# A change to a kernel

A Trainium2 kernel in raw Bass. Each change is traced through the code before it is run; then its result is given, and at the end why.

## The inputs

From the reference program:

~~~python
D_MODEL = 1024
BATCH = 1
SEQ = 256
DEPTH = 2
GRID_W = 64
CTX_LEN = 256
N_EVEN = (DEPTH + 1) // 2
N_ODD = DEPTH // 2
N_MOD = 6
NORM_EPS = 1e-6
ROPE_BASE = 10000.0
Q_BLOCK = 128
NEG_INF = -1e30
A_GROUPS = 4
A_GROUP_DIM = 128
A_WIDTH = A_GROUPS * A_GROUP_DIM
CHUNK = 128
B_HEADS = 4
B_HEAD_DIM = 64
B_WIDTH = B_HEADS * 2 * B_HEAD_DIM
EVEN_IN = 2 * A_WIDTH + 3 * B_WIDTH
C_HEADS = 8
C_HEAD_DIM = 64
C_WIDTH = C_HEADS * C_HEAD_DIM
WIN_H = 8
WIN_W = 16
D_HEADS = 4
D_NOPE = 64
D_ROPE = 32
D_VDIM = 128
Q_LORA = 256
KV_LORA = 128
D_WIDTH = D_HEADS * D_VDIM
ODD_IN = 3 * C_WIDTH + Q_LORA + KV_LORA + D_ROPE
MIX_WIDTH = A_WIDTH + B_WIDTH
D_FF = 2816
N_EXPERTS = 8
TOP_K = 2
D_FF_EXPERT = 3584
kernel_name = 'hybrid_diffusion_trunk'
~~~

The reference program's inputs, by name, type and shape:

~~~text
x: float32 [1, 256, 1024]
c: float32 [1, 1024]
ctx: float32 [1, 256, 1024]
c_ctx: float32 [1024]
w_mod: float32 [2, 1024, 6144]
b_mod: float32 [2, 6144]
norm_g: float32 [2, 4, 1024]
ev_w_in: float32 [1, 1024, 2560]
ev_w_out: float32 [1, 1024, 1024]
sgu_w: float32 [1, 4, 128, 128]
sgu_b: float32 [1, 4, 128]
sgu_g: float32 [1, 512]
diff_lq1: float32 [1, 64]
diff_lk1: float32 [1, 64]
diff_lq2: float32 [1, 64]
diff_lk2: float32 [1, 64]
diff_subln_g: float32 [1, 128]
ffn_w1: float32 [1, 1024, 2816]
ffn_w3: float32 [1, 1024, 2816]
ffn_w2: float32 [1, 2816, 1024]
od_w_in: float32 [1, 1024, 1952]
od_w_out: float32 [1, 1024, 1024]
na_rpb: float32 [1, 8, 15, 31]
mla_gq: float32 [1, 256]
mla_w_uq: float32 [1, 256, 384]
mla_gkv: float32 [1, 128]
mla_w_ukv: float32 [1, 128, 768]
router_w: float32 [1, 1024, 8]
moe_w1: float32 [1, 8, 1024, 3584]
moe_w3: float32 [1, 8, 1024, 3584]
moe_w2: float32 [1, 8, 3584, 1024]
~~~

## The kernel

This version passes the check below. Parts that the changes do not touch are left out, as marked.

~~~python
import math
import numpy as np
import concourse.bass as bass
from concourse import mybir
from contextlib import ExitStack
F32 = mybir.dt.float32
F32R = mybir.dt.float32r
I32 = mybir.dt.int32
U32 = mybir.dt.uint32
ALU = mybir.AluOpType
ACT = mybir.ActivationFunctionType
AX = mybir.AxisListType.X
P = 128
D = 1024
KT = D // P
CTX = 256
TOK = 512
SEQ = 256
TT = TOK // P
# ... lines 20 to 30 left out
NE = 8
# ... lines 32 to 34 left out
NRAW = 6
NSPLIT = 2
NSP_E = 3
# ... lines 38 to 42 left out
V_NG, V_C, V_GQ, V_GKV, V_SUB, V_SG, V_ALL = 0, 64, 80, 82, 83, 84, 88
# ... lines 44 to 76 left out
def weight_units(w):
# ... lines 78 to 81 left out
    units = [("direct", "sgu", [(0, (4, P), w["sgu_w"][0].rearrange("g p q -> p g q"))])]
# ... lines 83 to 102 left out
def expert_order():
    order = [("a", 0), ("b", 0)]
    for j in range(1, JE):
        order += [("a", j), ("b", j), ("d", j - 1)]
# ... lines 107 to 112 stand in the diff
        def sb(name, shape, dt=F32):
            return ctx.enter_context(nc.sbuf_tensor(name, shape, dt))
        sems = {}
        def S(name):
            if name not in sems:
                sems[name] = ctx.enter_context(nc.semaphore(name))
            return sems[name]
# ... lines 120 to 122 left out
        X = sb("residual", [P, KT, TOK])
        HH = sb("h_high", [P, KT, TOK], F32R)
        HL = sb("h_low", [P, KT, TOK], F32R)
        Y = sb("y", [P, KT, TOK])
        CON = sb("constants", [P, C_ALL])
# ... lines 128 to 130 left out
        VC = sb("vector_cols", [P, V_ALL])
# ... lines 132 to 134 left out
        MT = sb("mod_tiles", [64, 2, P])
        MOD = sb("modulation", [P, 2, 48, 2])
        VEC = sb("affine", [P, 2, 4, KT, 2])
        SM = sb("small", [P, 64])
        OVS = ExitStack()
# ... lines 140 to 146 stand in the diff
        PS = [ctx.enter_context(nc.psum_tensor(f"bank{i}", [P, 512], F32)) for i in range(8)]
        ident, ones = CON[:, C_ID:C_ID + P], CON[:, C_ONE:C_ONE + P]
# ... lines 149 to 155 left out
        QK, V, U = ov(0, 4096, 8, 512), ov(4096, 2048, 4, 512), ov(6144, 2048, 4, 512)
        SV, OUN = ov(8192, 2048, 4, 512), ov(10240, 2048, 4, 512)
        WST, SBB = Y[:, 7, :], Y[:, 6, :]
        PB = Y[:, 0:4, :]
        PT = Y[:, 4:6, :]
        QC, KC, VCT = ov(0, 1024, 4, 256), ov(1024, 2048, 4, 512), ov(3072, 2048, 4, 512)
# ... lines 162 to 166 left out
        YACC = Y[:, :, 0:256]
        HTH = HH[:, 0:4, :].rearrange("p (t f) n -> p t (f n)", t=2)
        HTL = HL[:, 0:4, :].rearrange("p (t f) n -> p t (f n)", t=2)
        YG, GE, SIL = X[:, 0:4, 0:256], X[:, 4:6, 0:256], X[:, 6:8, 0:256]
        RT = ov(10752, 512)
        OUTT = ov(4096, 2048, 2, 1024)
        UNITS = weight_units(w)
        need, count = [], [0] * NRAW
        release, ns, nd = [], 0, 0
        split_at, direct_at = [], []
        of = {}
# ... lines 178 to 205 left out
        def raw_of(r):
            return RAW[:, r % NRAW, :]
# ... lines 208 to 212 left out
        def item_used(b, e, i):
            return S("e_slots"), e * NU + (b * NE * NU + NSP_E + 2 * i + 2)
        def halves(c0):
            return [(0, 0, 256), (1, 256, 512)] if c0 == 0 else [(1, 0, 256)]
        def norm(name, nt, src, width, dim, ready, scratch=(SQ, RS)):
# ... lines 218 to 222 left out
        N = {
            "n0": norm("n0", KT, xs(0), TOK, D, ("x_in", lambda t: t + 1)),
            "n1": norm("n1", KT, ys(0), TOK, D, ("y_evac0", lambda t: t + 1)),
            "n2": norm("n2", KT, xs(0), TOK, D, ("n1_res", lambda t: t + 1)),
            "n3": norm("n3", KT, ys(0), TOK, D, ("ffn_evac", lambda t: KT)),
            "n4": norm("n4", KT, xs(0), TOK, D, ("n3_res", lambda t: t + 1)),
# ... lines 229 to 239 left out
        tiles = 0
# ... lines 241 to 245 left out
        def act_square(act, n, t):
            act.wait_ge(S(n["ready"][0]), n["ready"][1](t))
            if t >= 2:
                act.wait_ge(S("squares_used"), n["tiles_before"] + t - 1)
            act.activation(n["sq"][:, t % 2, :n["width"]], n["src"](t), ACT.Square).then_inc(S("squares"), 1)
# ... lines 251 to 257 left out
        def pe_sum(pe, n, t):
            pe.wait_ge(S("squares"), n["tiles_before"] + t + 1)
            pe.matmul(PS[6][:, :n["width"]], ones, n["sq"][:, t % 2, :n["width"]],
                      start=(t == 0), stop=(t == n["nt"] - 1)).then_inc(S("squares_used"), 1)
# ... lines 262 to 269 left out
        def dve_rstd(dve, n):
            dve.wait_ge(*norm_root(n["name"]))
            r = n["rs"][:, :n["width"]]
            link(dve, dve.reciprocal(r, r))
# ... lines 274 to 280 left out
                dve.tensor_tensor(TMP[:, t % 2, :wd], n["src"](t), RS[:, :wd], ALU.mult)\
# ... lines 282 to 310 left out
                dve.tensor_tensor(TMP[:, t % 2, :wd], n["src"](t), RS[:, :wd], ALU.mult)\
# ... lines 312 to 336 left out
            def to(s):
                while at[0] <= min(s, ns - 1):
                    one(eng, at[0])
                    at[0] += 1
# ... lines 341 to 347 left out
        def unit_used(s):
            if s in of["down"]:
                return S("gk_used"), 2 * of["down"].index(s) + 2
            return S("bank_full"), full_after[s]
# ... lines 352 to 374 left out
        def pe_mod(pe, s):
            i = mod_index[s]
            if i % 2 == 0 and i >= 2:
                pe.wait_ge(S("mod_rows"), i // 2)
            pe.wait_ge(S("split_low_done"), s + 1)
            o = PS[7][:, 256 * (i % 2):256 * (i % 2) + 256]
            for k in range(KT):
                for half in (SPH, SPL):
                    last = pe.matmul(o, SCR[:, 4 * k:4 * k + P], half[:, s % NSPLIT, 256 * k:256 * k + 256],
                                     start=(k == 0 and half is SPH), stop=(k == KT - 1 and half is SPL))
            last.then_inc(S("bank_full"), 1)
        def act_mod(act, s):
            i = mod_index[s]
            if i % 2 == 0:
# ... lines 389 to 408 stand in the diff
            l, m0 = t // 3, 16 * (t % 3)
            dve.wait_ge(S("mod_full"), t + 1)
            dve.tensor_tensor(MOD[:, l, m0:m0 + 16, :], PS[6][:, 0:32].rearrange("p (m v) -> p m v", v=2),
                              BM[:, 48 * l + m0:48 * l + m0 + 16].rearrange("p (m o) -> p m o", o=1)
                              .to_broadcast([P, 16, 2]), ALU.add).then_inc(S("mod_evac"), 1)
# ... lines 414 to 419 left out
        for h in range(4):
            for qb in range(4):
                nk = 2 if qb < 2 else 4
                att0.append(dict(
                    q=[QK[64 * m:64 * m + 64, h, P * qb:P * qb + P] for m in range(2)],
                    k=[QK[64 * m:64 * m + 64, 4 + h, 0:P * nk] for m in range(2)],
                    nk=nk, scale=1.0 / math.sqrt(64), bias=None, v=[V[:, kt, P * h:P * h + P] for kt in range(nk)],
                    o=slice(0, P), dst=(h, P * qb)))
        att1 = []
        for h in range(8):
            for qb in range(2):
                p0 = 64 * (h % 2)
                att1.append(dict(
                    q=[QC[p0:p0 + 64, h // 2, P * qb:P * qb + P]], k=[KC[p0:p0 + 64, h // 2, :]],
                    nk=4, scale=1.0 / math.sqrt(64), bias=(h, qb), v=[VCT[:, kt, 64 * h:64 * h + 64] for kt in range(4)],
                    o=slice(p0, p0 + 64), dst=(h // 2, 256 + P * qb)))
        for h in range(4):
            for qb in range(2):
                att1.append(dict(
                    q=[QD[0:96, h, P * qb:P * qb + P]], k=[KD[0:96, h, :]],
# ... lines 440 to 457 stand in the diff
                    if i >= 2:
                        pe.wait_ge(S(f"pt{a}"), i - 1)
                    for kt in range(u["nk"]):
                        last = pe.transpose(PS[4][:, P * kt:P * kt + P], PB[:, 2 * ((i - 1) % 2), P * kt:P * kt + P],
                                            ident)
                    last.then_inc(S(f"ptrans{a}"), 1)
                if i >= 2:
                    u = units[i - 2]
                    pe.wait_ge(S(f"pt{a}"), i - 1)
                    if i >= 3:
                        pe.wait_ge(S(f"o_evac{a}"), i - 2)
                    for kt in range(u["nk"]):
                        last = pe.matmul(PS[5][u["o"], :P], u["v"][kt], PT[:, i % 2, P * kt:P * kt + P],
                                         start=(kt == 0), stop=(kt == u["nk"] - 1))
                    last.then_inc(S(f"o{a}"), 1)
        def act_attention(act, a, units):
            for i in range(len(units) + 2):
                if i < len(units):
# ... lines 476 to 480 left out
                    for m in range(len(u["q"])):
                        src = PB[:, 2 * (i % 2), :n] if u["bias"] else PS[2 * (i % 2) + m][:, :n]
# ... lines 483 to 499 left out
        def dve_attention(dve, a, units):
            for i in range(len(units) + 2):
# ... lines 502 to 543 left out
                if i >= 2:
# ... lines 545 to 549 left out
                    else:
                        dve.wait_ge(S("o_high"), i - 1)
# ... lines 552 to 576 stand in the diff
# ... lines 577 to 644 left out
        def _(pool):
            pool.dma_start(Y[:, 0:4, :].rearrange("p (t f) n -> p t (f n)", t=2),
                           w["ctx"][0].rearrange("(t p) d -> p t d", p=P)).then_inc(S("tokens_in"), 16)
            pool.dma_start(Y[:, 4:8, :].rearrange("p (t f) n -> p t (f n)", t=2),
                           w["x"][0].rearrange("(t p) d -> p t d", p=P)).then_inc(S("tokens_in"), 16)
            for i, k in enumerate(("diff_lq1", "diff_lk1", "diff_lq2", "diff_lk2")):
# ... lines 651 to 662 stand in the diff
# ... lines 663 to 678 left out
        def _(act):
# ... lines 680 to 683 left out
            act.activation(SC[:, :, 1], VC[:, V_C + 8:V_C + 16], ACT.Silu).then_inc(S("silu_c"), 1)
# ... lines 685 to 688 left out
            to = upto(act, act_split)
            to(0)
            act.wait_ge(S("lam_dots"), 1)
# ... lines 692 to 700 stand in the diff
            for g, s in run("ev"):
                to(g + 1)
                if s is None:
                    act_mod(act, g)
                    continue
                for j in range(2):
                    act.wait_ge(*bank_full(g, j))
                    b = PS[j]
                    if s < 2:
                        act.activation(U[:, 2 * s + j, :], b[:, :], ACT.Gelu_apprx_tanh).then_inc(S("ev_evac"), 1)
                    elif s < 4:
                        dst = SV[:, 2 * j:2 * j + 2, 256 * (s - 2):256 * (s - 1)]
                        act.activation(dst, b[:, :].rearrange("p (t n) -> p t n", t=2), ACT.Gelu_apprx_tanh)\
                           .then_inc(S("ev_evac"), 1)
                    elif s < 8:
                        act.activation(QK[:, 2 * (s - 4) + j, :], b[:, :], ACT.Copy).then_inc(S("ev_evac"), 1)
                    else:
                        dst = V[:, 2 * j:2 * j + 2, 256 * (s - 8):256 * (s - 7)]
                        act.activation(dst, b[:, :].rearrange("p (t n) -> p t n", t=2), ACT.Copy)\
                           .then_inc(S("ev_evac"), 1)
                if s == 4:
# ... lines 722 to 727 stand in the diff
# ... lines 728 to 825 left out
            for i in range(4):
                act.wait_ge(S("htok_full"), i + 1)
                t, f = i // 2, i % 2
                act.activation(HTH[:, t, 512 * f:512 * f + 512], PS[i][:, :], ACT.Copy).then_inc(S("htok_high"), 1)
            act.wait_ge(S("top_diff"), 1)
            act.activation(RT[:, 64:66], RT[:, 66:68], ACT.Exp).then_inc(S("top_exp"), 1)
            def experts(b):
# ... lines 833 to 847 stand in the diff
                    for i, (kind, j) in enumerate(ORDER):
                        for u in (2 * i, 2 * i + 1):
                            act.wait_ge(S(f"eraw{u % NRAW}"), e * (16 * NU // NRAW)
                                        + (16 * (NE * NU // NRAW) * b + 16 * (u // NRAW + 1)))
# ... lines 852 to 857 stand in the diff
                            act.wait_ge(*item_used(b, e, i - 1))
# ... lines 859 to 863 left out
                        if kind == "d" and j == JE - 2:
# ... lines 865 to 875 stand in the diff
# ... lines 876 to 883 left out
        def _(dve):
# ... lines 885 to 899 left out
            link(dve, dve.tensor_tensor(SM[:, 6:7], SM[:, 5:6], SM[:, 4:5], ALU.subtract))
# ... lines 901 to 925 stand in the diff
                        last = dve.bn_stats(Y[:, 5, 8 * t:8 * t + 6], SV[:, t, :])
                    link(dve, last)
                    for t in range(TT):
# ... lines 929 to 932 left out
                if s == 5:
                    dve.wait_ge(S("sgu_std"), 1)
                    link(dve, dve.reciprocal(SM[:, 40:44], SM[:, 36:40]))
                    for t in range(TT):
                        last = dve.tensor_scalar(SV[:, t, :], SV[:, t, :], Y[:, 5, 64 + 2 * t:65 + 2 * t],
                                                 SM[:, 40 + t:41 + t], ALU.subtract, ALU.mult)
                    last.then_inc(S("sgu_v"), 1)
            dve_mod_third(dve, 2)
# ... lines 941 to 962 stand in the diff
# ... lines 963 to 1014 left out
                    last = dve.scalar_tensor_tensor(n["src"](t), n["src"](t), VC[:, gain + t:gain + t + 1],
                                                    n["rs"][:, :n["width"]], ALU.mult, ALU.mult)
# ... lines 1017 to 1027 left out
            dve.wait_ge(S("n5_res"), KT)
# ... lines 1029 to 1033 left out
            EXP, DIF, G1, G2 = RT[:, 64:66], RT[:, 66:68], RT[:, 68:70], RT[:, 70:72]
            SEL = RT[:, 80:96].rearrange("p (t e) -> p t e", t=2)
            GATE = RT[:, 96:112].rearrange("p (t e) -> p t e", t=2)
# ... lines 1037 to 1043 stand in the diff
                last = dve.max(MX[:, t, :], LG[:, t, :])
# ... lines 1045 to 1048 left out
            dve.tensor_tensor(DIF, MX[:, :, 1], MX[:, :, 0], ALU.subtract).then_inc(S("top_diff"), 1)
# ... lines 1050 to 1074 left out
            link(dve, dve.scalar_tensor_tensor(POS, PS[5][:, 0:16].rearrange("p (t e) -> p t e", t=2), 1.0, SEL,
                                          ALU.add, ALU.mult))
            link(dve, dve.tensor_scalar(POS, POS, -1.0, None, ALU.add))
# ... lines 1078 to 1083 stand in the diff
                if b:
                    dve.tensor_scalar(POS, POS, -float(CAP), None, ALU.add).then_inc(S("later_slots"), 1)
                    dve.wait_ge(S("later_slots"), 1)
                for t in range(2):
                    for e in range(NE):
                        dve.tensor_scalar(MP[:, t, e, :], CON[:, C_IOTA:C_IOTA + P], POS[:, t, e:e + 1], None,
                                          ALU.is_equal)
# ... lines 1091 to 1101 stand in the diff
                    dve.wait_ge(S("gt_high"), e * JE + (JE * NE * b + j + 1))
                    dve.tensor_tensor(GTL[:, j % 2, :], PS[6][:, :], GTH[:, j % 2, :].bitcast(F32), ALU.subtract)\
# ... lines 1104 to 1106 left out
                with dve.Fori(0, NE) as e:
                    for i, (kind, j) in enumerate(ORDER):
                        for u in (2 * i, 2 * i + 1):
                            dve.wait_ge(S("e_high"), e * NU + (g0 + u + 1))
                            hi, lo = esplit(u)
# ... lines 1112 to 1118 stand in the diff
                        if kind == "b":
                            dve.wait_ge(*item_used(b, e, i - 1))
# ... lines 1121 to 1123 left out
                            dve.tensor_tensor(GE, PS[2 * (j % 2) + 1][:, :].rearrange("p (a n) -> p a n", a=2), SIL,
                                              ALU.mult).then_inc(S("ge_free"), 1)
                        if kind == "d" and j == JE - 2:
# ... lines 1127 to 1152 stand in the diff
            dve_residual(dve, N["n7"], 1, 1, 256)
        @block.tensor
        def _(pe):
            pe.wait_ge(S("consts_in"), 16)
            pe.wait_ge(S("rows_in"), 8 * 16)
# ... lines 1158 to 1181 stand in the diff
                if s is None:
                    pe_mod(pe, g)
# ... lines 1184 to 1205 stand in the diff
                if h >= 1:
# ... lines 1207 to 1320 left out
            pe.sem_inc(S("e_slots"), NSP_E)
            pe.wait_ge(S("ident_r"), 1)
            def experts(b):
# ... lines 1324 to 1330 stand in the diff
                                         start=(t == 0), stop=(t == 1))
# ... lines 1332 to 1338 left out
                def dispatch(e, r):
                    for f in range(4):
                        n = 0
                        for t in range(2):
                            for half in (HTH, HTL):
# ... lines 1344 to 1357 stand in the diff
                    for q in range(2):
                        u = 2 * i + q
                        pe.wait_ge(S("e_low"), e * NU + (g0 + u + 1))
# ... lines 1361 to 1369 left out
                def turn(e, j):
# ... lines 1371 to 1374 left out
                    for k in range(4):
                        src = g[:, k // 2, P * (k % 2):P * (k % 2) + P]
                        last = pe.transpose(PS[6][:, P * k:P * k + P], src, ident)
                    last.then_inc(S("gt_full"), 1)
                def down(e, i, j):
                    pe.wait_ge(S("gt_low"), e * JE + (JE * NE * b + j + 1))
                    for q in range(2):
                        u = 2 * i + q
                        pe.wait_ge(S("e_low"), e * NU + (g0 + u + 1))
                        hi, lo = esplit(u)
                        for k in range(2):
                            kk = 2 * q + k
                            gs = slice(P * kk, P * kk + P)
                            for c in range(2):
                                a = slice(D * k + 512 * c, D * k + 512 * c + 512)
                                last = three(pe, PS[4 + c][:, :], GTH[:, j % 2, gs], GTL[:, j % 2, gs], hi[:, a],
                                             lo[:, a], j == 0 and kk == 0, j == JE - 1 and kk == 3)
# ... lines 1392 to 1404 stand in the diff
                            up(e, i, "b", j).then_inc(S("e_slots"), 1)
                        elif j < JE - 1:
                            down(e, i, j).then_inc(S("e_slots"), 1)
# ... lines 1408 to 1430 stand in the diff
            with pe.If(more > 0):
                experts(1)
            pe_sums(pe, N["n7"])
            for i in range(4):
                pe.wait_ge(S("n7_res"), 4 * (i % 2) + 4)
                for k in range(4):
                    src = X[:, 4 * (i % 2) + k, CTX + P * (i // 2):CTX + P * (i // 2) + P]
# ... lines 1438 to 1458 left out
~~~

## The check

Each version is built for the chip and then run in the instruction-level simulator with its race detector on. The run must end, and the outputs must be finite and agree with the reference within bounds. A version can fail by a data race, a semaphore race, a deadlock, NaN or inf, wrong values, a read of memory that it has not written, or a refusal by the build. The simulator fills memory that was never written with NaN and refuses most reads of bytes that still belong to an earlier tile.

## Change 1, to the kernel above

~~~diff
--- before.py
+++ after.py
@@ -107,6 +107,8 @@
     return order + [("d", JE - 1)]
 ORDER = expert_order()
 NU = 2 * len(ORDER)
+XBANK = (7, 2)
+CBANK = (6, 7, 2, 3)
 def trunk(nc, w, out):
     ctx = ExitStack()
     with ctx:
@@ -140,7 +142,7 @@
         OV = OVS.enter_context(nc.sbuf_tensor("overlay", [P, 12288], F32))
         OVS.close()
         MP = sb("expert_onehot", [P, 2, NE + 1, CAP], F32R)
-        MPT = sb("expert_onehot_t", [P, NE, SEQ], F32R)
+        MPT = sb("expert_onehot_t", [P, NE + 1, SEQ], F32R)
         XEH, XEL = sb("xe_high", [P, KT, CAP], F32R), sb("xe_low", [P, KT, CAP], F32R)
         GTH, GTL = sb("gt_high", [P, 2, 512], F32R), sb("gt_low", [P, 2, 512], F32R)
         YEH, YEL = sb("ye_high", [P, D], F32R), sb("ye_low", [P, D], F32R)
@@ -389,20 +391,27 @@
                 return
             n = i // 2
             act.wait_ge(*unit_used(s))
-            if n >= 2:
-                act.wait_ge(S(f"mod_moved{n % 2}"), 64 * (n // 2))
+            if n >= 6:
+                act.wait_ge(S(f"mod_moved{n % 2}"), 64 * ((n - 4) // 2))
+            elif n >= 2:
+                act.wait_ge(S(f"first_moved{n % 2}"), 64 * (n // 2))
             act.activation(MROW[32 * (n % 2):32 * (n % 2) + 4, :], PS[7][0:4, :], ACT.Copy).then_inc(S("mod_rows"), 1)
-        def pool_mod(pool, n):
-            pool.wait_ge(S("mod_rows"), n + 1)
+            if n < 4:
+                move_rows(act, n, f"first_moved{n % 2}")
+        def move_rows(eng, n, moved):
+            eng.wait_ge(S("mod_rows"), n + 1)
             if n >= 8 and n % 4 == 0:
-                pool.wait_ge(S("mod_full"), n // 4 - 1)
+                eng.wait_ge(S("mod_full"), n // 4 - 1)
             for r in range(4):
-                pool.dma_start(MT[16 * r + 4 * (n % 4):16 * r + 4 * (n % 4) + 4, (n // 4) % 2, :],
+                eng.dma_start(MT[16 * r + 4 * (n % 4):16 * r + 4 * (n % 4) + 4, (n // 4) % 2, :],
                                MROW[32 * (n % 2) + r:32 * (n % 2) + r + 1, :].rearrange("r (m c) -> r m c", m=4))\
-                    .then_inc(S(f"mod_moved{n % 2}"), 16)
+                    .then_inc(S(moved), 16)
         def pe_mod_third(pe, t):
             for b in range(2):
-                pe.wait_ge(S(f"mod_moved{b}"), 64 * 2 * (t + 1))
+                if t == 0:
+                    pe.wait_ge(S(f"first_moved{b}"), 64 * 2)
+                else:
+                    pe.wait_ge(S(f"mod_moved{b}"), 64 * 2 * t)
             pe.matmul(PS[6][:, 0:32], MT[0:64, t % 2, :], CON[0:64, C_SEL:C_SEL + 32],
                       start=True, stop=True).then_inc(S("mod_full"), 1)
         def dve_mod_third(dve, t):
@@ -440,18 +449,19 @@
                     nk=4, scale=1.0 / math.sqrt(96), bias=None, v=[VD[:, kt, P * h:P * h + P] for kt in range(4)],
                     o=slice(0, P), dst=(4 + h, 256 + P * qb)))
         NB_ = len(att1) - 8
-        def pe_attention(pe, a, units, between=None):
+        def pe_attention(pe, a, units):
+            def scores(i):
+                u = units[i]
+                if i >= 2:
+                    pe.wait_ge(S(f"exp{a}"), i - 1)
+                for m in range(len(u["q"])):
+                    last = pe.matmul(PS[2 * (i % 2) + m][:, :P * u["nk"]], u["q"][m], u["k"][m],
+                                     start=True, stop=True)
+                last.then_inc(S(f"scores{a}"), 1)
+            scores(0)
             for i in range(len(units) + 2):
-                if i < len(units):
-                    u = units[i]
-                    if i >= 2:
-                        pe.wait_ge(S(f"exp{a}"), i - 1)
-                    for m in range(len(u["q"])):
-                        last = pe.matmul(PS[2 * (i % 2) + m][:, :P * u["nk"]], u["q"][m], u["k"][m],
-                                         start=True, stop=True)
-                    last.then_inc(S(f"scores{a}"), 1)
-                if between is not None:
-                    between(i)
+                if i + 1 < len(units):
+                    scores(i + 1)
                 if 1 <= i <= len(units):
                     u = units[i - 1]
                     pe.wait_ge(S(f"prob{a}"), i)
@@ -552,25 +562,46 @@
                         dve.tensor_tensor(HL[u["o"], t, c:c + P], PS[5][u["o"], :P],
                                           HH[u["o"], t, c:c + P].bitcast(F32), ALU.subtract)\
                            .then_inc(S("o_evac1"), 1)
+        def pe_sgu(pe, g):
+            if g >= 2:
+                pe.wait_ge(S("sgu_mixed"), g - 1)
+            for t in range(TT):
+                last = pe.matmul(PS[2 + g % 2][:, P * t:P * t + P], SV[:, t, P * g:P * g + P], WST[:, P * g:P * g + P],
+                                 start=True, stop=True)
+            last.then_inc(S("sgu_full"), 1)
+        def dve_sgu(dve, g):
+            t1 = Y[:, 4 + g % 2, :]
+            dve.wait_ge(S("sgu_full"), g + 1)
+            if g >= 2:
+                dve.wait_ge(S("sgu_out"), g - 1)
+            bias = SBB[:, P * g:P * g + P].rearrange("p (o n) -> p o n", o=1).to_broadcast([P, TT, P])
+            dve.scalar_tensor_tensor(t1.rearrange("p (t n) -> p t n", t=TT),
+                                     PS[2 + g % 2][:, :].rearrange("p (t n) -> p t n", t=TT),
+                                     VC[:, V_SG + g:V_SG + g + 1], bias, ALU.mult, ALU.add)\
+               .then_inc(S("sgu_mixed"), 1)
+            dve.wait_ge(S("sgu_mixed"), g + 1)
+            dve.tensor_tensor(U[:, g, :], t1, U[:, g, :], ALU.mult).then_inc(S("sgu_out"), 1)
         def ropes(l):
             if l == 0:
                 return [(QK[:, t, CTX:TOK], CON[:, C_R0:C_R0 + P], TAB[:, 0, :], TAB[:, 1, :]) for t in range(8)]
             r, c, s = CON[0:96, C_R1:C_R1 + 96], TAB[0:96, 2, :], TAB[0:96, 3, :]
             return [(QD[0:96, h, :], r, c, s) for h in range(4)] + [(KD[0:96, h, CTX:TOK], r, c, s) for h in range(4)]
-        def pe_rope(pe, l, ready):
-            for i, (x, r, c, s) in enumerate(ropes(l)):
+        def pe_rope(pe, l, ready, tiles=range(8)):
+            for i in tiles:
+                x, r, c, s = ropes(l)[i]
                 pe.wait_ge(*ready(i))
                 if i >= 2:
                     pe.wait_ge(S(f"rot_sin{l}"), i - 1)
-                pe.matmul(PS[2 + i % 2][0:x.shape[0], :SEQ], r, x, start=True, stop=True).then_inc(S(f"rot{l}"), 1)
-        def dve_rope(dve, l):
-            for i, (x, r, c, s) in enumerate(ropes(l)):
+                pe.matmul(PS[4 + i % 2][0:x.shape[0], :SEQ], r, x, start=True, stop=True).then_inc(S(f"rot{l}"), 1)
+        def dve_rope(dve, l, tiles=range(8)):
+            for i in tiles:
+                x, r, c, s = ropes(l)[i]
                 n = x.shape[0]
                 t1, t2 = Y[0:n, i % 2, 0:256], Y[0:n, i % 2, 256:512]
                 dve.wait_ge(S(f"rot{l}"), i + 1)
                 if i >= 2:
                     dve.wait_ge(S(f"roped{l}"), i - 1)
-                dve.tensor_tensor(t1, PS[2 + i % 2][0:n, :SEQ], s, ALU.mult).then_inc(S(f"rot_sin{l}"), 1)
+                dve.tensor_tensor(t1, PS[4 + i % 2][0:n, :SEQ], s, ALU.mult).then_inc(S(f"rot_sin{l}"), 1)
                 link(dve, dve.tensor_tensor(t2, x, c, ALU.mult))
                 dve.wait_ge(S(f"rot_sin{l}"), i + 1)
                 dve.tensor_tensor(x, t1, t2, ALU.add).then_inc(S(f"roped{l}"), 1)
@@ -651,12 +682,10 @@
                 pool.dma_start(OV[:, 256 + 64 * i:320 + 64 * i], bass.AP(w[k].tensor, 0, [[0, P], [1, 64]]))\
                     .then_inc(S("lambda_in"), 16)
             pool.dma_start(TAB[:, :, :].rearrange("p a b -> p (a b)"), w["angles"]).then_inc(S("angles_in"), 16)
-            for n in range(4):
-                pool_mod(pool, n)
             pool.wait_ge(S("x_in"), KT)
             pool.dma_start(SBB, bass.AP(w["sgu_b"].tensor, 0, [[0, P], [1, 512]])).then_inc(S("sgu_b_in"), 16)
             for n in range(4, 24):
-                pool_mod(pool, n)
+                move_rows(pool, n, f"mod_moved{n % 2}")
             pool.wait_ge(S("n4_hl"), KT)
             for i in range(NB_):
                 h, qb = att1[i]["bias"]
@@ -692,9 +721,9 @@
             act.activation(SM[:, 4:6], SM[:, 2:4], ACT.Exp).then_inc(S("lam_exp"), 1)
             act.wait_ge(S("eps"), 1)
             for s in range(8):
+                act_square(act, N["n0"], s)
                 to(s + 1)
                 act_mod(act, s)
-                act_square(act, N["n0"], s)
             act_root(act, N["n0"])
             act.wait_ge(S("affine"), 1)
             act_modulate(act, N["n0"], 0, 0, 0)
@@ -722,6 +751,7 @@
                     act.wait_ge(S("sgu_var"), 1)
                     act.activation(SM[:, 36:40], SM[:, 32:40].rearrange("p (t c) -> p t c", c=2)[:, :, 1] if False
                                    else SM[:, 28:32], ACT.Sqrt, bias=SM[:, 0:1]).then_inc(S("sgu_std"), 1)
+            act.wait_ge(*unit_used(of["ev"][-1]))
             for g in range(4):
                 act.wait_ge(S("sgu_out"), g + 1)
                 act.activation(HH[:, g, :], U[:, g, :], ACT.Copy).then_inc(S("sgu_high"), 1)
@@ -833,15 +863,20 @@
                 g0 = b * NE * NU
                 for i in range(4):
                     act.wait_ge(S("pt_full"), 4 * b + i + 1)
-                    act.activation(MPT[:, 2 * i:2 * i + 2, :], PS[i][:, :].rearrange("p (e n) -> p e n", e=2),
+                    act.activation(MPT[:, 2 * i + 1:2 * i + 3, :], PS[i][:, :].rearrange("p (e n) -> p e n", e=2),
                                    ACT.Copy).then_inc(S("mpt_done"), 1)
                 def xe_high(e, r):
                     act.wait_ge(S("xe_full"), e * 2 + (2 * (NE + 1) * b + r + 1))
-                    act.activation(XEH[:, 4 * r:4 * r + 4, :], PS[7][:, :].rearrange("p (f n) -> p f n", f=4),
+                    act.activation(XEH[:, 4 * r:4 * r + 4, :], PS[XBANK[r]][:, :].rearrange("p (f n) -> p f n", f=4),
                                    ACT.Copy).then_inc(S("xe_high"), 1)
                 def gt_high(e, j):
                     act.wait_ge(S("gt_full"), e * JE + (JE * NE * b + j + 1))
                     act.activation(GTH[:, j % 2, :], PS[6][:, :], ACT.Copy).then_inc(S("gt_high"), 1)
+                def ye_high(e):
+                    for c in range(2):
+                        act.wait_ge(S("yg"), e * 2 + (2 * (NE + 1) * b + c + 1))
+                        act.activation(YEH[:, 512 * c:512 * c + 512], YG[:, 2 * c:2 * c + 2, :], ACT.Copy)\
+                           .then_inc(S("ye_high"), 1)
                 xe_high(0, 0)
                 xe_high(0, 1)
                 with act.Fori(0, NE) as e:
@@ -852,6 +887,7 @@
                             act.wait_ge(S("e_slots"), e * NU + (g0 + u + 1))
                             act.activation(esplit(u)[0], RAW[:, u % NRAW, :], ACT.Copy).then_inc(S("e_high"), 1)
                         if i == 0:
+                            ye_high(e)
                             continue
                         kind, j = ORDER[i - 1]
                         if kind == "a":
@@ -865,11 +901,7 @@
                             xe_high(e + 1, 0)
                             gt_high(e, JE - 1)
                             xe_high(e + 1, 1)
-                    for c in range(2):
-                        act.wait_ge(S("yg"), e * 2 + (2 * NE * b + c + 1))
-                        act.activation(YEH[:, 512 * c:512 * c + 512],
-                                       YG[:, 2 * c:2 * c + 2, :].rearrange("p a n -> p a n") if False else
-                                       YG[:, 2 * c:2 * c + 2, :], ACT.Copy).then_inc(S("ye_high"), 1)
+                ye_high(NE)
             experts(0)
             more = act.value_load(SM[0:1, 60:61].bitcast(I32))
             with act.If(more > 0):
@@ -901,25 +933,34 @@
             link(dve, dve.tensor_scalar(SM[:, 1:2], SM[:, 6:7], -LAM_INIT, None, ALU.add))
             dve.wait_ge(S("cols_done"), 2)
             link(dve, dve.tensor_scalar(SM[:, 24:25], VC[:, V_SUB:V_SUB + 1], 1.0 - LAM_INIT, None, ALU.mult))
-            for f in range(KT):
-                dve.wait_ge(S("x_full"), f + 1)
-                dve.tensor_copy(X[:, f, :], PS[f % 2][:, :]).then_inc(S("x_in"), 1)
-            dve.wait_ge(S("direct_used"), 1)
-            dve.tensor_copy(WST, PS[2][:, :]).then_inc(S("wst"), 1)
             dve.wait_ge(S("silu_high"), 1)
             scr = SCR[:, 0:4 * KT].rearrange("p (k c) -> p k c", c=4)
             dve.tensor_tensor(scr[:, :, 2:4], SC[:, :, :], scr[:, :, 0:2].bitcast(F32), ALU.subtract)\
                .then_inc(S("silu_low"), 1)
             to = upto(dve, dve_split)
-            to(8)
+            for f in range(KT):
+                dve.wait_ge(S("x_full"), f + 1)
+                dve.tensor_copy(X[:, f, :], PS[f % 2][:, :]).then_inc(S("x_in"), 1)
+                to(f)
+            to(KT)
+            dve.wait_ge(S("direct_used"), 1)
+            dve.wait_ge(S("x_in"), KT)
+            dve.tensor_copy(WST, PS[2][:, :]).then_inc(S("wst"), 1)
+            dve_rstd(dve, N["n0"])
             dve_mod_third(dve, 0)
             dve_affine(dve, 0, 0, 1.0, 8).then_inc(S("affine"), 1)
-            dve_rstd(dve, N["n0"])
             dve_modulate(dve, N["n0"], 0)
             for g, s in run("ev"):
                 to(g + 1)
                 if s == 6:
                     dve_mod_third(dve, 1)
+                    dve.wait_ge(S("sgu_b_in"), 16)
+                if s in (6, 7):
+                    dve_sgu(dve, 2 * s - 12)
+                    dve_sgu(dve, 2 * s - 11)
+                if s in (8, 9):
+                    dve.wait_ge(S("angles_in"), 16)
+                    dve_rope(dve, 0, range(4 * s - 32, 4 * s - 28))
                 if s == 4:
                     dve.wait_ge(S("ev_evac"), 8)
                     for t in range(TT):
@@ -941,22 +982,8 @@
             dve_affine(dve, 0, 1, 0.0, 16)
             dve_affine(dve, 0, 2, 1.0, 32)
             dve_affine(dve, 0, 3, 0.0, 40).then_inc(S("affine"), 1)
-            dve.wait_ge(S("angles_in"), 16)
-            dve_rope(dve, 0)
-            dve.wait_ge(S("sgu_b_in"), 16)
             dve.wait_ge(*unit_used(of["ev"][-1]))
             for g in range(4):
-                t1 = Y[:, 4 + g % 2, :]
-                dve.wait_ge(S("sgu_full"), g + 1)
-                if g >= 2:
-                    dve.wait_ge(S("sgu_out"), g - 1)
-                bias = SBB[:, P * g:P * g + P].rearrange("p (o n) -> p o n", o=1).to_broadcast([P, TT, P])
-                dve.scalar_tensor_tensor(t1.rearrange("p (t n) -> p t n", t=TT),
-                                         PS[g % 2][:, :].rearrange("p (t n) -> p t n", t=TT),
-                                         VC[:, V_SG + g:V_SG + g + 1], bias, ALU.mult, ALU.add)\
-                   .then_inc(S("sgu_mixed"), 1)
-                dve.wait_ge(S("sgu_mixed"), g + 1)
-                dve.tensor_tensor(U[:, g, :], t1, U[:, g, :], ALU.mult).then_inc(S("sgu_out"), 1)
                 dve.wait_ge(S("sgu_high"), g + 1)
                 dve.tensor_tensor(HL[:, g, :], U[:, g, :], HH[:, g, :].bitcast(F32), ALU.subtract)\
                    .then_inc(S("mix0"), 1)
@@ -1037,7 +1064,7 @@
             T1 = RT[:, 112:128].rearrange("p (t e) -> p t e", t=2)
             T2 = RT[:, 128:144].rearrange("p (t e) -> p t e", t=2)
             POS = RT[:, 144:160].rearrange("p (t e) -> p t e", t=2)
-            CNT, GSL = RT[:, 160:168], RT[:, 176:184]
+            CNT, GSL = RT[:, 160:168], RT[:, 176:185]
             dve.wait_ge(S("direct_used"), len(direct_at))
             link(dve, dve.tensor_copy(LG, PS[4][:, 0:16].rearrange("p (t e) -> p t e", t=2)))
             for t in range(2):
@@ -1078,6 +1105,8 @@
             link(dve, dve.tensor_reduce(SM[:, 56:57], PS[5][:, 16:24], AX, ALU.max))
             link(dve, dve.tensor_scalar(SM[:, 57:58], SM[:, 56:57], float(CAP), None, ALU.is_gt))
             dve.tensor_copy(SM[:, 60:61].bitcast(I32), SM[:, 57:58]).then_inc(S("flag_ready"), 1)
+            dve.memset(GSL[:, 0:1], 0.0)
+            dve.memset(MPT[:, 0, :].bitcast(F32), 0.0)
             link(dve, dve.memset(YACC, 0.0))
             def experts(b):
                 g0 = b * NE * NU
@@ -1091,11 +1120,34 @@
                     last = dve.tensor_scalar(MP[:, t, NE, :], CON[:, C_IOTA:C_IOTA + P], 0.0, None, ALU.mult)
                 last.then_inc(S("onehot"), 1)
                 dve.wait_ge(S("gslot_full"), b + 1)
-                dve.tensor_copy(GSL, PS[5][:, 32:40]).then_inc(S("gslot"), 1)
+                dve.tensor_copy(GSL[:, 1:NE + 1], PS[5][:, 32:40]).then_inc(S("gslot"), 1)
                 dve.wait_ge(S("gslot"), b + 1)
+                if b == 0:
+                    for c in range(2):
+                        dve.memset(PS[4 + c][:, :], 0.0).then_inc(S("y_clear"), 1)
+                    dve.wait_ge(S("y_clear"), 2)
+                def gated(e):
+                    dve.wait_ge(S("e_slots"), e * NU + (g0 + NSP_E))
+                    for c in range(2):
+                        dve.tensor_scalar(YG[:, 2 * c:2 * c + 2, :],
+                                          PS[4 + c][:, :].rearrange("p (a n) -> p a n", a=2),
+                                          GSL[:, e:e + 1] if isinstance(e, int) else GSL[:, bass.ds(e, 1)], None,
+                                          ALU.mult).then_inc(S("yg"), 1)
+                    for c in range(2):
+                        dve.wait_ge(S("ye_high"), e * 2 + (2 * (NE + 1) * b + c + 1))
+                        ysl = slice(512 * c, 512 * c + 512)
+                        dve.tensor_tensor(YEL[:, ysl].rearrange("p (a n) -> p a n", a=2), YG[:, 2 * c:2 * c + 2, :],
+                                          YEH[:, ysl].bitcast(F32).rearrange("p (a n) -> p a n", a=2), ALU.subtract)\
+                           .then_inc(S("ye_low"), 1)
+                def gather(e):
+                    for r in range(4):
+                        dve.wait_ge(S("comb_full"), e * 4 + (4 * (NE + 1) * b + r + 1))
+                        acc = YACC[:, 2 * r:2 * r + 2, :]
+                        dve.tensor_tensor(acc, PS[CBANK[r]][:, :].rearrange("p (f n) -> p f n", f=2), acc, ALU.add)\
+                           .then_inc(S("comb_done"), 1)
                 def xe_low(e, r):
                     dve.wait_ge(S("xe_high"), e * 2 + (2 * (NE + 1) * b + r + 1))
-                    dve.tensor_tensor(XEL[:, 4 * r:4 * r + 4, :], PS[7][:, :].rearrange("p (f n) -> p f n", f=4),
+                    dve.tensor_tensor(XEL[:, 4 * r:4 * r + 4, :], PS[XBANK[r]][:, :].rearrange("p (f n) -> p f n", f=4),
                                       XEH[:, 4 * r:4 * r + 4, :].bitcast(F32), ALU.subtract)\
                        .then_inc(S("xe_low"), 1)
                 def gt_low(e, j):
@@ -1112,7 +1164,10 @@
                             dve.tensor_tensor(lo, RAW[:, u % NRAW, :], hi.bitcast(F32), ALU.subtract)\
                                .then_inc(S("e_low"), 1)
                         if i == 0:
+                            gated(e)
                             continue
+                        if i == 1:
+                            gather(e)
                         kind, j = ORDER[i - 1]
                         if kind == "a" and j >= 1:
                             gt_low(e, j - 1)
@@ -1127,26 +1182,12 @@
                             xe_low(e + 1, 0)
                             gt_low(e, JE - 1)
                             xe_low(e + 1, 1)
-                    dve.wait_ge(*item_used(b, e, len(ORDER) - 1))
-                    for c in range(2):
-                        dve.tensor_scalar(YG[:, 2 * c:2 * c + 2, :],
-                                          PS[4 + c][:, :].rearrange("p (a n) -> p a n", a=2),
-                                          GSL[:, bass.ds(e, 1)], None, ALU.mult).then_inc(S("yg"), 1)
-                    for c in range(2):
-                        dve.wait_ge(S("ye_high"), e * 2 + (2 * NE * b + c + 1))
-                        ysl = slice(512 * c, 512 * c + 512)
-                        dve.tensor_tensor(YEL[:, ysl].rearrange("p (a n) -> p a n", a=2), YG[:, 2 * c:2 * c + 2, :],
-                                          YEH[:, ysl].bitcast(F32).rearrange("p (a n) -> p a n", a=2), ALU.subtract)\
-                           .then_inc(S("ye_low"), 1)
-                    for r in range(4):
-                        dve.wait_ge(S("comb_full"), e * 4 + (4 * NE * b + r + 1))
-                        acc = YACC[:, 2 * r:2 * r + 2, :]
-                        dve.tensor_tensor(acc, PS[6 + r % 2][:, :].rearrange("p (f n) -> p f n", f=2), acc, ALU.add)\
-                           .then_inc(S("comb_done"), 1)
+                gated(NE)
+                gather(NE)
             experts(0)
             more = dve.value_load(SM[0:1, 60:61].bitcast(I32))
             with dve.If(more > 0):
-                dve.wait_ge(S("comb_done"), 4 * NE)
+                dve.wait_ge(S("comb_done"), 4 * (NE + 1))
                 experts(1)
             dve.tensor_scalar(SM[:, 61:62], SM[:, 0:1], 1.0, None, ALU.mult).then_inc(S("moe_done"), 1)
             dve_rstd(dve, N["n7"])
@@ -1158,24 +1199,25 @@
             pe.transpose(PS[0][:, 0:96], OV[0:96, 0:P], CON[0:96, C_ID:C_ID + 96]).then_inc(S("cols_full"), 1)
             pe.transpose(PS[1][:, 0:V_ALL], OV[0:V_ALL, P:2 * P], CON[0:V_ALL, C_ID:C_ID + V_ALL])\
               .then_inc(S("cols_full"), 1)
+            pe.wait_ge(S("raw0"), need[0])
+            for g in range(4):
+                last = pe.transpose(PS[2][:, P * g:P * g + P], raw_of(0)[:, P * g:P * g + P], ident)
+            last.then_inc(S("direct_used"), 1)
             pe.wait_ge(S("tokens_in"), 32)
             pe.wait_ge(S("cols_done"), 2)
             for f in range(KT):
                 if f >= 2:
                     pe.wait_ge(S("x_in"), f - 1)
                 for t in range(TT):
-                    c = f * P
-                    src = Y[:, 2 * t:2 * t + 2, :].rearrange("p f n -> p (f n)")[:, c:c + P]
+                    src = Y[:, 2 * t:2 * t + 2, :].rearrange("p f n -> p (f n)")[:, f * P:f * P + P]
                     last = pe.transpose(PS[f % 2][:, P * t:P * t + P], src, ident)
                 last.then_inc(S("x_full"), 1)
-            pe.wait_ge(S("raw0"), need[0])
-            for g in range(4):
-                last = pe.transpose(PS[2][:, P * g:P * g + P], raw_of(0)[:, P * g:P * g + P], ident)
-            last.then_inc(S("direct_used"), 1)
-            pe.wait_ge(S("silu_low"), 1)
-            for s in range(8):
-                pe_mod(pe, s)
-                pe_sum(pe, N["n0"], s)
+                if f == 0:
+                    pe.wait_ge(S("silu_low"), 1)
+                pe_mod(pe, f)
+                if f >= 1:
+                    pe_sum(pe, N["n0"], f - 1)
+            pe_sum(pe, N["n0"], KT - 1)
             pe.wait_ge(*norm_root("n0"))
             pe_mod_third(pe, 0)
             for g, s in run("ev"):
@@ -1184,22 +1226,18 @@
                     continue
                 if s in (6, 9):
                     pe_mod_third(pe, 1 if s == 6 else 2)
+                if s in (6, 7):
+                    if s == 6:
+                        pe.wait_ge(S("sgu_v"), 1)
+                        pe.wait_ge(S("wst"), 1)
+                    pe_sgu(pe, 2 * s - 12)
+                    pe_sgu(pe, 2 * s - 11)
+                if s in (8, 9):
+                    pe_rope(pe, 0, lambda i: (S("ev_evac"), 9 + i), range(4 * s - 32, 4 * s - 28))
                 kind = "t" if s in (2, 3, 8, 9) else "f"
                 free = [(S("ev_evac"), 2 * s - 1 + j) if s else None for j in range(2)]
                 gemm_unit(pe, g, kind, 0, PS, free, "n0_hl" if s == 0 else None)
-            pe_rope(pe, 0, lambda i: (S("ev_evac"), 9 + i))
-            pe.wait_ge(S("sgu_v"), 1)
-            pe.wait_ge(S("wst"), 1)
-            pe.wait_ge(S("ev_evac"), 20)
-            for g in range(4):
-                if g >= 2:
-                    pe.wait_ge(S("sgu_mixed"), g - 1)
-                for t in range(TT):
-                    last = pe.matmul(PS[g % 2][:, P * t:P * t + P], SV[:, t, P * g:P * g + P], WST[:, P * g:P * g + P],
-                                     start=True, stop=True)
-                last.then_inc(S("sgu_full"), 1)
             pe.wait_ge(S("roped0"), 8)
-            pe.wait_ge(S("sgu_mixed"), 4)
             pe.wait_ge(S("mod_evac"), 3)
             pe_attention(pe, 0, att0)
             for h in range(4):
@@ -1324,7 +1362,7 @@
                 g0 = b * NE * NU
                 pe.wait_ge(S("onehot"), b + 1)
                 if b:
-                    pe.wait_ge(S("comb_done"), 4 * NE * b)
+                    pe.wait_ge(S("comb_done"), 4 * (NE + 1) * b)
                 for e in range(NE):
                     for t in range(2):
                         last = pe.matmul(PS[5][:, 32 + e:33 + e], MP[:, t, e, :].bitcast(F32), GATE[:, t, e:e + 1],
@@ -1344,14 +1382,15 @@
                                 k = P * (4 * r + f)
                                 rhs = MP[:, t, e, :] if isinstance(e, int) else \
                                     MP[:, t, bass.ds(e, 1), :].rearrange("p a n -> p (a n)")
-                                last = pe.matmul(PS[7][:, P * f:P * f + P], half[:, t, k:k + P], rhs,
+                                last = pe.matmul(PS[XBANK[r]][:, P * f:P * f + P], half[:, t, k:k + P], rhs,
                                                  start=(n == 0), stop=(n == 3))
                                 n += 1
                     last.then_inc(S("xe_full"), 1)
+                pe.wait_ge(S("mpt_done"), 4 * b + 4)
                 dispatch(0, 0)
-                pe.wait_ge(S("xe_low"), 2 * (NE + 1) * b + 1)
                 dispatch(0, 1)
-                pe.wait_ge(S("mpt_done"), 4 * b + 4)
+                if b == 0:
+                    pe.wait_ge(S("y_clear"), 2)
                 pe.wait_ge(S("gslot"), b + 1)
                 def up(e, i, xkind, j):
                     bank = PS[2 * (j % 2) + (xkind == "b")]
@@ -1392,13 +1431,28 @@
                         if q == 0:
                             last.then_inc(S("e_slots"), 1)
                     return last
+                def combine(e):
+                    for r in range(4):
+                        pe.wait_ge(S("ye_low"), e * 2 + (2 * (NE + 1) * b + r // 2 + 1))
+                        for f in range(2):
+                            k = P * (2 * r + f)
+                            o = PS[CBANK[r]][:, 256 * f:256 * f + 256]
+                            rhs = MPT[:, e, :] if isinstance(e, int) else \
+                                MPT[:, bass.ds(e, 1), :].rearrange("p a n -> p (a n)")
+                            pe.matmul(o, YEH[:, k:k + P], rhs, start=True, stop=False)
+                            last = pe.matmul(o, YEL[:, k:k + P], rhs, start=False, stop=True)
+                        last.then_inc(S("comb_full"), 1)
                 with pe.Fori(0, NE) as e:
                     pe.wait_ge(S("xe_low"), e * 2 + (2 * (NE + 1) * b + 2))
                     for i, (kind, j) in enumerate(ORDER):
                         if kind == "a":
                             if j >= 2:
                                 pe.wait_ge(S("ge_free"), e * JE + (JE * NE * b + j))
+                            if j == 1:
+                                pe.wait_ge(S("comb_done"), e * 4 + (4 * (NE + 1) * b + 4))
                             up(e, i, "a", j).then_inc(S("e_slots"), 1)
+                            if j == 0:
+                                combine(e)
                             if j >= 1:
                                 turn(e, j - 1)
                         elif kind == "b":
@@ -1408,23 +1462,10 @@
                             if j == JE - 2:
                                 dispatch(e + 1, 0)
                                 turn(e, JE - 1)
-                                pe.wait_ge(S("xe_low"), e * 2 + (2 * (NE + 1) * b + 3))
                                 dispatch(e + 1, 1)
                         else:
                             down(e, i, j).then_inc(S("e_slots"), 1)
-                    pe.wait_ge(S("xe_low"), e * 2 + (2 * (NE + 1) * b + 4))
-                    for r in range(4):
-                        pe.wait_ge(S("ye_low"), e * 2 + (2 * NE * b + r // 2 + 1))
-                        if r >= 2:
-                            pe.wait_ge(S("comb_done"), e * 4 + (4 * NE * b + r - 1))
-                        for f in range(2):
-                            k = P * (2 * r + f)
-                            o = PS[6 + r % 2][:, 256 * f:256 * f + 256]
-                            rhs = MPT[:, bass.ds(e, 1), :].rearrange("p a n -> p (a n)")
-                            pe.matmul(o, YEH[:, k:k + P], rhs, start=True, stop=False)
-                            last = pe.matmul(o, YEL[:, k:k + P], rhs, start=False, stop=True)
-                        last.then_inc(S("comb_full"), 1)
-                    pe.wait_ge(S("comb_done"), e * 4 + (4 * NE * b + 4))
+                combine(NE)
             pe.sem_inc(S("ge_free"), 1)
             experts(0)
             more = pe.value_load(SM[0:1, 60:61].bitcast(I32))
~~~

### Trace

1. Hunks in order.
- Constants: `XBANK = (7, 2)` and `CBANK = (6, 7, 2, 3)` are added. MPT grows by one expert row, 1 KiB per partition.
- Modulation rows: n = 0..3 move from the pool queue to ACT, on `first_moved0/1`. `mod_moved` now counts from n = 4.
- Attention: `scores(i+1)` is issued one unit ahead, and `between` goes.
- Helpers `pe_sgu`/`dve_sgu` use banks 2, 3. The rope moves to banks 4, 5 and is split by tile ranges.
- Start: the direct transpose moves ahead of the x transposes, and x transposes, modulation and sums are interleaved.
- Even layer: SGU runs at s = 6, 7 and the rope at s = 8, 9. The waits `ev_evac` 20 and `sgu_mixed` 4 go from PE.
- Experts: combine and gating are delayed by one expert. The zero row is MPT[0]/GSL[0], `y_clear` is new, and counts use NE+1.

2. Do the row-move counts agree? Each n gives four DMAs of 16. For n = 2, 3 ACT waits for 64 on `first_moved`; for n = 4, 5 it waits for 128, the full n = 0..3 count per parity. For n = 6 it waits for `mod_moved0` 64, which is n = 4; for n = 8 it waits for 128, which is n = 4 and 6. Third 0 wants 128 on both `first_moved` semaphores. Third 1 wants `mod_moved` 128 (n = 4..7), and third 2 wants 256. Each wait needs every increment then issued, so the page "DMA: Bandwidth & Descriptors" of the Trainium skill, which trusts only the full count, is respected. MT slot reuse at n = 8 waits for `mod_full` 1.

3. Can the interleaved start deadlock? At f = 0 PE transposes, then needs `silu_low` and split 0. DVE writes `silu_low` before the loop and runs `to(0)` after its first copy, and ACT ran `to(0)` early. At f = 1 split 1 comes from ACT's `to(1)` after square 0, which needs `x_in` 1. Square 2 needs `squares_used` 1, given by `pe_sum` 0 at f = 1. At f = 7 square 7 needs six sums, and PE has issued sum 5 at f = 6. DVE's `to(8)` needs ACT's `to(8)`, whose slot was freed by unit 6. No cycle appears. WST over Y[7] is written after all eight `x_full`, so token reads are over.

4. SGU at s = 6: PE waits for `sgu_v` and `wst`, then writes banks 2 and 3. g = 2, 3 wait for `sgu_mixed` 1, 2. DVE writes Y[5] at g = 1 after waiting for `sgu_full`, which follows `sgu_v`, so the statistics in Y[5] have been read. U was evacuated before `ev_evac` 8, waited for at s = 4. SBB is covered by `sgu_b_in`.

5. Rope: tile i waits for `ev_evac` 9 + i. Tile 0 needs 9 (QK tile 0), and tile 7 needs 16, which is unit 7's second half. Banks 4, 5 have no printed user in this loop.

6. The removed waits before attention. `sgu_mixed` 4 guarded the SGU banks. Scores 1 writes banks 2, 3; PE still waits for `roped0` 8, and DVE reaches the rope only after its own `sgu_mixed` 4 wait. That one is replaced.

7. What of `ev_evac` 20? Units write banks 0 and 1, and ACT evacuates them with `b = PS[j]` and `.then_inc(S("ev_evac"), 1)`. Unit s brings the count to 2s + 2, so s = 9, the last two V column blocks, gives 19 and 20. Unit 9's own `free` waits are 17 and 18, covering unit 8 only.

After the loop PE runs `pe.wait_ge(S("roped0"), 8)`, `pe.wait_ge(S("mod_evac"), 3)`, then `pe_attention`. There `scores(0)` has no wait because i < 2. att0[0] has nk = 2 and two maps, so it writes PS[0][:, :256] and PS[1][:, :256] with `start=True`.

8. Does either remaining wait imply count 20? `roped0` 8 comes from DVE tiles 4..7 at s = 9. Their PE matmuls are issued before unit 9's gemm, and they need only `ev_evac` 16. `mod_evac` 3 comes from `dve_mod_third(dve, 2)`, which waits for `mod_full` 3, issued by PE at s = 9 before the gemm. DVE's `to(g + 1)` depends at most on ACT's `to(g + 1)`, which stands ahead of ACT's evacuation of g. The `unit_used(of["ev"][-1])` waits on ACT and DVE come later and hold PE back from nothing. None of these follows ACT's reads for unit 9.

The order yielded by `run("ev")` is left out. Several modulation units after s = 9 would tie PE to later ACT work; no printed line shows any.

9. The consequence: PE finishes unit 9 and, with rope and modulation third probably long complete, starts scores into bank 0 while ACT copies bank 0 or 1. The PSUM page of the Trainium skill says a TensorE write and a ScalarE read in one bank and quadrant at once is a collision, so matmul order on PE gives no protection. V could also receive scores instead of values.

10. Attention lookahead otherwise: scores(2) waits for `exp` 1 and reuses banks 0, 1. scores(i+1) precedes the transpose of unit i - 1, and `exp` of i - 1 does not need that transpose's successors. No cycle.

11. Experts. At turn e, `gated(e)` waits for e_slots e·NU + g0 + 3, the end of the previous expert. e = 0 reads banks 4, 5 cleared under `y_clear`. MPT[e] and GSL[e] both shift by one. `combine(e)` follows the a0 product; b0 uses bank 1, and a1, which uses bank 2, waits for `comb_done` 4e + 4 in the first pass. The down product overwrites banks 4, 5 only after that. At e = 7, `dispatch(8, 1)` fills bank 2 after `turn(e, JE - 1)`. `combine(NE)` waits for `ye_low`, which DVE gives after both `xe_low` reads. Second-pass counts use 2(NE+1) and 4(NE+1), matching nine rounds.

12. Deadlock in the split slots? u = 3 needs one used unit, and PE's a0 gives two before combine. Closed.

13. MPT[0] is zeroed through `.bitcast(F32)` and later read as F32R. Whether the builder demands a rounding producer is not stated by the Trainium skill; it stays a small build risk. The extra 1 KiB cannot be totalled from the printed lines.

14. Weighing: the counts of the modulation, SGU, rope and expert parts close. The unguarded access is `scores(0)` into banks 0 and 1 against ACT's evacuation of unit 9, left open by the dropped `ev_evac` 20 wait. The forecast is a data race reported there. The remaining doubts are the hidden tail of `run("ev")` and the F32R memset.

Verdict before the run: it fails with a data race (chance of passing: 21 in 100).

### Result

The version failed with a data race.

~~~text
PsumBankConflict: PSUM bank conflict (core 0): PE WRITE(bank0) and the earlier Activation READ(bank0) both use PSUM bank 0, partitions 0-31, and nothing orders them: the earlier instruction is Activation instruction #121 and engine PE is only synchronized with Activation instructions through #120.
Prior Instruction I-1644 : ACT Activation wait:S[bank_full]>=43 out=[dt.float32@overlay_set+4352:[[12288, 128], [512, 2], [1, 256]]] in=[dt.float32@bank0_set:[[512, 128], [1, 512]], 0, 1, 0] func=ActivationFunctionType.Copy  update:S[ev_evac]++1
Current Instruction I-6796 :  PE Matmult wait:S[mod_evac]>=3 out=[dt.float32@bank0_set:[[512, 128], [1, 256]]] in=[dt.float32@overlay_set+2048:[[12288, 64], [1, 256]], dt.float32@overlay_set:[[12288, 64], [1, 128]]] start_tensor_calc=True stop_tensor_calc=True tile_size=(64, 128) tile_position=(0, 0) 
~~~

## Trying a fix

Steps 7 to 9 found this fault: ACT instruction #121 is unit 9's first `V` evacuation (overlay 4352), and the PE write after `mod_evac` 3 is `scores(0)`. Attention needs `ev_evac` 20 restored beside `roped0`; there it covers banks 0 and 1 and leaves the interleaving intact.

~~~diff
--- before.py
+++ after.py
@@ -1238,4 +1238,5 @@
                 free = [(S("ev_evac"), 2 * s - 1 + j) if s else None for j in range(2)]
                 gemm_unit(pe, g, kind, 0, PS, free, "n0_hl" if s == 0 else None)
+            pe.wait_ge(S("ev_evac"), 20)
             pe.wait_ge(S("roped0"), 8)
             pe.wait_ge(S("mod_evac"), 3)
~~~

Ten units with two evacuations each make exactly 20, so both ACT reads of unit 9 end before `scores(0)` and `scores(1)` begin. ACT needs only banks that PE has already filled, so the wait adds no cycle. What remains is code that the stopped run may not have reached: the odd rope on banks 4 and 5, whose neighbours are left out, and the delayed combine, whose printed counts close. A pass is likelier than a hidden second fault. Chance of passing: 78 in 100.

The patched version passed the check.

The run confirms that the restored wait removes the reported conflict and brings no deadlock; the patched version was not run on a chip. It cures the fault and gives up only the overlap of the first scores with unit 9's evacuation. "ACT needs only banks that PE has already filled" is false: `to(g + 1)` stands before each evacuation, and `act_mod` waits in the modulation turns.

## Why change 1 failed

The deciding rule is in the message and on the Trainium skill's page "PSUM — Partial Sum Buffer": two engines must not use one bank and quadrant at once. Before the change, `pe.wait_ge(S("ev_evac"), 20)` stood ahead of the SGU products, which also used banks 0 and 1, and by its place it protected attention as well. The SGU work moved into the loop and the wait was dropped.

By that page an overlapping TensorE write and ScalarE read raise `PSUM_COLLISION` and the reads mostly return wrong data, so a chip would be harmed when they overlap (not run).

The trace in hindsight. Steps 7 and 8 decided it: the dropped count of 20, and the finding that neither remaining wait reaches ACT's evacuation of unit 9. Step 7's "the last two V column blocks" is loose: unit 9 fills columns 256:512, which are two head blocks of 128, but the increments 19 and 20 stand for its two pairs of token tiles. Step 2's "Each wait needs every increment then issued" does not hold for third 1: the row moves of n = 8 wait for `mod_rows` 9 and `mod_full` 1, and neither places them after third 1's wait. That is harmless, because ACT writes row 8 only after `mod_moved0` 128, so its increments come after those that third 1 counts; n = 9 is ordered likewise on `mod_moved1`. Step 8 left the order yielded by `run("ev")` open; the message settles that nothing there ties PE to the read. Step 13's doubts about the F32R memset and the space are settled by the patched version, which keeps both and passes. Steps 3 and 12 rest partly on left-out split and `up` lines; the patched version shows no fault there.

To carry over. When work standing between two phases is moved and its waits are moved or dropped, check for each PSUM bank and quadrant that the next phase uses that the remaining waits, directly or through other engines, put its first use there after every other engine's last use in the previous phase.
